# A change to a kernel

A Trainium2 kernel in raw Bass. Each change is traced through the code before it is run; then its result is given, and at the end why.

## The inputs

From the reference program:

~~~python
D_MODEL = 1024
BATCH = 1
SEQ = 512
DEPTH = 1
HEAD_DIM = 64
A_HEADS = 6
A_BRANCHES = ((128, 1), (512, 4), (2048, 16))
B_HEADS = 4
B_KEY_DIM = 32
B_VAL_DIM = 64
B_GATE_RANK = 16
B_GATE_TAU = 16.0
B_CHUNK = 16
C_HEADS = 6
C_BLOCK = 256
C_TOPK = 3
C_QCHUNK = 16
REL_BUCKETS = 32
REL_MAX_DIST = 2048
D_FF = 4 * D_MODEL
EPS = 1e-6
NEG_INF = -1e30
A_WIDTH = A_HEADS * HEAD_DIM
B_QK = B_HEADS * B_KEY_DIM
B_WIDTH = B_HEADS * B_VAL_DIM
C_WIDTH = C_HEADS * HEAD_DIM
MIX_WIDTH = A_WIDTH + B_WIDTH + C_WIDTH
IN_SIZES = (A_WIDTH, A_WIDTH, A_WIDTH, B_QK, B_QK, B_WIDTH, B_WIDTH, B_GATE_RANK, C_WIDTH, C_WIDTH, C_WIDTH)
IN_WIDTH = sum(IN_SIZES)
DEPTH_2 = 2
CTX_LEN = 256
GRID_W = 64
FOURIER_GROUPS = 4
FOURIER_GD = 64
FOURIER_W = FOURIER_GROUPS * FOURIER_GD
ATT_HEADS = 8
ATT_KV_HEADS = 2
ATT_GROUP = ATT_HEADS // ATT_KV_HEADS
ATT_W = ATT_HEADS * HEAD_DIM
ATT_KV_W = ATT_KV_HEADS * HEAD_DIM
HG_HEADS = 4
HG_DK = 64
HG_DV = 64
HG_W = HG_HEADS * HG_DK
def setup_inputs(seed=0):
    out = dict(first_inputs(seed))
    for name, value in second_inputs(seed + 1).items():
        if name != "x":
            out[name + "_2"] = value
    return out
def setup_inputs(seed=0):
    import zlib
    import numpy as np
    out = dict(_drawn_inputs(seed))
    spreads = {}
    factors = {'norm1_w': 2.951,
     'gla_b_a': 3.081,
     'gla_norm_w': 6.65,
     'q_norm_2': 8.0,
     'k_norm_2': 8.0,
     'hg_norm_2': 7.691,
     'final_norm_2': 2.707}
    for name, (base, spread) in spreads.items():
        noise = np.random.default_rng([zlib.crc32(name.encode()), seed]).standard_normal(out[name].shape)
        drawn = base * np.exp(spread * noise) if base else spread * noise
        out[name] = __import__('jax').numpy.asarray(drawn.astype(out[name].dtype))
    for name, factor in factors.items():
        out[name] = (out[name] * factor).astype(out[name].dtype)
    return out
~~~

## The kernel

This version passes the check below. Parts that the changes do not touch are left out, as marked.

~~~python
import math
from contextlib import ExitStack
import numpy as np
import concourse.bass as bass
from concourse import mybir
F32 = mybir.dt.float32
F32R = mybir.dt.float32r
I32 = mybir.dt.int32
ALU = mybir.AluOpType
ACT = mybir.ActivationFunctionType
AX = mybir.AxisListType
P = 128
D = 1024
KT = D // P
SEQ = 512
CTX = 256
TOK = SEQ + CTX
# ... lines 18 to 21 left out
PW = 256
# ... lines 23 to 30 left out
LAYERS = 2
# ... lines 32 to 36 left out
CH = 32
LAG = 6
COLS = {}
for _name, _n in (("norm1", 8), ("norm2", 8), ("final1", 8), ("final2", 8), ("gla_b", 1), ("gla_norm", 2),
                  ("qn", 2), ("kn", 2), ("hgn", 2), ("lb", 8), ("b_ada", 96), ("c", 16), ("sel", 8)):
    COLS[_name] = (sum(n for _, n in COLS.values()), _n)
NCOLS = sum(n for _, n in COLS.values())
def w_panels():
# ... lines 45 to 58 left out
    phases["out1"] = [t_panel("w_out", i * PW, PW, "resid", 2 * i, "x") for i in range(4)]
# ... lines 60 to 63 left out
    for l in range(LAYERS):
# ... lines 65 to 77 left out
        for g in range(3):
# ... lines 79 to 85 left out
            phases[f"ff2_{l}_{g}"] = q
    return phases
def panel_places():
    places, size = {}, {}
    for name, panels in w_panels().items():
        for w, row, kt, c0, ncol, _ in panels:
            places[w, row, c0] = (size.get(w, 0), kt, ncol)
            size[w] = size.get(w, 0) + P * kt * ncol
# ... lines 94 to 112 left out
def blocks_kernel(nc, dram, out_t):
# ... lines 114 to 121 left out
    ada_until = {"in1": (2, ADA_IN_FIRST), "out1": (1, 16), "ff1_0": (1, 24), "ff1_1": (1, ADA_BOTH), "ff2_0_0": (2, 40), "ff2_0_1": (2, len(ada))}
    for name in order:
        where[name] = []
        every, until = ada_until.get(name, (1, 0))
# ... lines 126 to 138 left out
    with ExitStack() as ctx:
# ... lines 140 to 143 left out
        def put(name, shape, dt=F32, offset=None):
            size = 4 * math.prod(shape[1:])
            if offset is None:
# ... lines 147 to 150 left out
        class Signal:
            def __init__(self, handle, base=0, tally=None):
                self.sem, self.base, self.tally = handle, base, [0] if tally is None else tally
# ... lines 154 to 160 left out
        x, _ = put("x", [P, KT, SEQ])
# ... lines 162 to 164 left out
        w_lo, _ = put("w_lo", [P, 2, KT, PW], F32R)
# ... lines 166 to 175 left out
        cols, _ = put("cols", [P, NCOLS])
        ident, _ = put("ident", [P, P])
        ones, _ = put("ones", [P, P])
        head_mean, _ = put("head_mean", [P, P])
        ones_r, _ = put("ones_r", [P, P], F32R)
        masks, _ = put("masks", [P, 2, CH], I32)
        reset, _ = put("reset", [P, TOK])
        mods, _ = put("mods", [P, LAYERS, 48, 2])
# ... lines 184 to 186 left out
        small, _ = put("small", [P, 160])
        lbs, _ = put("lbs", [P, LAYERS, 2, 2, 2])
# ... lines 189 to 220 left out
        def scan_room(tag, at_, H, T, att_at=None):
            room = {}
            o = at_
            def take(name, n, copies=1):
                nonlocal o
                for c in range(copies):
                    full = f"{name}{c}" if copies > 1 else name
                    room[full] = over(f"{tag}_{full}", [P, n], o)
# ... lines 229 to 243 left out
            if att_at is not None:
# ... lines 245 to 267 left out
        PS = [ctx.enter_context(nc.psum_tensor(f"PS{i}", [P, 1024], F32)) for i in range(4)]
# ... lines 269 to 286 left out
        s_adac = sem("ada_columns_turned")
# ... lines 288 to 299 left out
        v_step = sem("dve_step")
# ... lines 301 to 326 left out
        job_of = {}
# ... lines 328 to 330 left out
        for n, (i, j) in enumerate(jobs):
            job_of.setdefault(i, []).append(n)
# ... lines 333 to 348 left out
        sums_of, sums_after = {("norm", 0): PS[3], ("norm", 2): PS[0]}, {}
        norm_ends = {job_of[where[name][-1] if stream[where[name][-1]][0] != "ada" else where[name][-2]][-1]: norms
                     for name, norms in (("out1", [("norm", 1)]), ("ff1_3", [("norm", 3), ("final", 0)]),
                                         ("out2_0", [("norm", 4)]), ("ff2_0_2", [("norm", 5)]),
                                         ("out2_1", [("norm", 6)]), ("ff2_1_2", [("norm", 7)]))}
        turn_of, owner = 0, {}
        for n, (i, j) in enumerate(jobs):
            slot_of.append(turn_of % (2 if stream[i][0].startswith("w_in2") else 4))
            before_in.append(owner.get(slot_of[-1]))
            owner[slot_of[-1]] = n
            turn_of = slot_of[-1] + 1
            for st in norm_ends.get(n, ()):
                sums_of[st] = PS[turn_of % 4]
                sums_after[st] = owner.pop(turn_of % 4)
                turn_of += 1
        def slot(n):
            return PS[slot_of[n]]
        closed_by = {mains[rank[i] + 1]: i for i in opening}
        halves_until = {i: n + 1 for n, i in enumerate(sorted(opening)) if stream[i][0] == "w_in_values"}
        def opened_of(i):
            return job_of[mains[rank[i] + 1]][0:4 if stream[i][0] == "w_in_values" else 2]
# ... lines 370 to 380 left out
        def _(sp):
# ... lines 382 to 384 left out
            for n, panel in enumerate(stream):
                if n == 1:
                    for dst, name in ((onehot, "onehot"), (rel, "rel"), (bias_add, "bias_add"), (ident, "ident"),
# ... lines 388 to 397 left out
                if n in third_of_in2:
                    l = third_of_in2[n]
                    sp.wait_ge(s_acc.sem, s_acc.at(job_of[where[f"in2_{l}"][0]][0]))
# ... lines 401 to 419 left out
                if panel[0] == "ada":
                    _, l, i = panel
                    src = dram[f"w_ada_{l}"][i * PW * D:(i + 1) * PW * D].rearrange("(p k n) -> p k n", p=P, k=KT)
                    sp.dma_start(raw[:, n % 3], src).then_inc(s_raw[n % 3].sem, 16)
                else:
                    w, row, kt, c0, ncol, _ = panel
# ... lines 426 to 429 left out
        def made(kind, i, name):
            if kind == "norm":
                parts = 2 if i in (4, 5) else 1
                return {"root": parts, "done": KT * (i == 7), "squared": KT, "summed": 1,
                        "added": KT - 2}.get(name, KT * parts * (i != 7))
            if kind == "final":
                return {"squared": KT, "added": KT - 2}.get(name, 1)
            if kind == "scan":
                return {"zps": i == 0, "z": i == 0, "keys": 4 * (i > 0), "f": 4 * (i > 0), "cleared": 1 + (i > 0)}.get(name, 1 if i == 0 else 4)
            if kind == "read":
                return {"means": 2, "root": 2, "product": 2, "written": int(i == 0)}.get(name, 1)
            if kind == "mix":
                return KT
            if kind == "att":
# ... lines 444 to 446 left out
                return {"scores": units, "max": units, "negated": 0 if i else 2 * n,
                        "diag": 0 if i else 2 * n, "turned": 2 * len(plan["steps"]), "biased": 0 if i else 2 * len(plan["steps"]), "exp": 2 * len(plan["steps"]),
                        "values": len(plan["steps"]), "added": 2 * (len(plan["steps"]) - (2 if i else 1) * n), "shift": int(i > 0),
                        "rounded": sum(len(g["rounds"]) for g in plan["groups"]), "strip": 16 * 12 * (i == 0)}.get(name, n)
            if kind == "four":
                nt = NX if i == LAYERS - 1 else NT
                return {"feat": nt, "f_tok": nt}.get(name, 2)
            if kind == "early":
                units, n = len(att2[i]["units"]), len(att2[i]["groups"])
                return {"swapped": 1, "k_copied": 1, "cleared": 2, "rounded": 8, "scores": units, "max": units,
                        "negated": n, "rows": 1, "floored": 4}.get(name, 5)
        def local(stage, name):
            kind, i = stage
            if (kind, name) not in stage_sems:
                stage_sems[kind, name] = sem(f"{kind}_{name}")
# ... lines 462 to 492 left out
            v.wait_ge(sqd.sem, sqd.at(k + 1))
            own = span(parts)
            total_ = square_in(st, 0)[:, own]
            nc.vector.tensor_tensor(total_, total_, square_in(st, k)[:, own], ALU.add).then_inc(added.sem, 1)
            v.wait_ge(added.sem, added.up())
        def norm_pe(p, st, parts):
            sqd, summed, added = (local(st, s) for s in ("squared", "summed", "added"))
            if st in sums_after:
                sem_, count_ = freed[sums_after[st]]
                p.wait_ge(sem_.sem, count_)
            p.wait_ge(added.sem, added.at(KT - 2))
            for k in (0, KT - 1):
                p.wait_ge(sqd.sem, sqd.at(k + 1))
                for src, own, dst, c in parts_of(parts):
                    mm = p.matmul(sums_of[st][:, dst], ones[:], square_in(st, k)[:, dst], start=k == 0, stop=k == KT - 1)
            mm.then_inc(summed.sem, 1)
        def norm_act(a, st, parts, vec, then=None):
            summed, scaled, high, root = (local(st, s) for s in ("summed", "scaled", "high", "root"))
            if st == ("norm", 0):
                nc.scalar.preload_act_table_set("natural_log_exp_and_others")
                for k in range(KT):
                    norm_square(a, st, parts, k)
            if st == ("norm", 0):
                act_split(a, 0)
            a.wait_ge(summed.sem, summed.at(1))
            to = final_root if st == ("final", 0) else rstd
            for src, own, dst, c in parts_of(parts):
                nc.scalar.activation(to[:, dst], sums_of[st][:, dst], ACT.Ln, bias=eps_sq if st == ("norm", 3) else eps,
                                     scale=1.0 / D).then_inc(a_step.sem, 1)
                a.wait_ge(a_step.sem, a_step.up())
                nc.scalar.activation(to[:, dst], to[:, dst], ACT.Exp, scale=-0.5).then_inc(root.sem, 1)
                a.wait_ge(root.sem, root.up())
            if vec is None:
                return
            for n, (src, own, dst, c) in enumerate(parts_of(parts)):
                for k in range(KT):
                    a.wait_ge(scaled.sem, scaled.at(KT * n + k + 1))
                    nc.scalar.activation(a_hi[:, k, dst], tmp[:, k % 2, dst], ACT.Identity, bias=vec(k, c)[1]).then_inc(high.sem, 1)
                    a.wait_ge(high.sem, high.up())
                    if n == 0 and k == 1 and then is not None:
                        act_split(a, rank[where[then][0]] + 1)
                    if n == 1:
                        yield
        def norm_dve(v, st, parts, vec):
            scaled, high, low = (local(st, s) for s in ("scaled", "high", "low"))
            root = local(st, "root")
            turns = [(n, part, k) for n, part in enumerate(parts_of(parts)) for k in range(KT)]
            def lower(n, part, k):
                src, own, dst, c = part
                if st == ("norm", 3) and k == KT - 3:
                    v.wait_ge(local(("final", 0), "summed").sem, local(("final", 0), "summed").at(1))
                v.wait_ge(high.sem, high.at(KT * n + k + 1))
                nc.vector.scalar_tensor_tensor(a_lo[:, k, dst], tmp[:, k % 2, dst], vec(k, c)[1],
                                                    a_hi[:, k, dst].bitcast(F32), ALU.add, ALU.subtract).then_inc(low.sem, 1)
                v.wait_ge(low.sem, low.up())
            for m, (n, part, k) in enumerate(turns):
                src, own, dst, c = part
                v.wait_ge(root.sem, root.at(n + 1))
                nc.vector.scalar_tensor_tensor(tmp[:, k % 2, dst], src[:, k, own], vec(k, c)[0],
                                                    rstd[:, dst], ALU.mult, ALU.mult).then_inc(scaled.sem, 1)
                v.wait_ge(scaled.sem, scaled.up())
                if m:
                    lower(*turns[m - 1])
            lower(*turns[-1])
        def final_dve(v, st, name):
            root = local(st, "root")
            v.wait_ge(root.sem, root.at(1))
            for k in range(KT):
                done = local(st, "done") if st[0] == "norm" else v_step
                r = rstd if st[0] == "norm" else final_root
                nc.vector.scalar_tensor_tensor(x[:, k, :], x[:, k, :], col(name, k), r[:, 0:SEQ],
                                                    ALU.mult, ALU.mult).then_inc(done.sem, 1)
                v.wait_ge(done.sem, done.up())
        def operand(i):
            return (hid_hi, hid_lo) if stream[i][0].startswith(("w_ff2", "w_down")) else (a_hi, a_lo)
        hid_jobs = {}
        count = 0
        for i in mains:
            if any(j[2] in ("relu2", "up") for j in stream[i][5]):
                count += len(stream[i][5])
# ... lines 573 to 578 stand in the diff
            if name in norm:
                return local(("norm", norm[name]), "low")
            if name.startswith("out"):
                return mixed(name)
            return None
        def pass_tick(beside, n=1):
            for _ in range(n):
                if beside is not None:
                    next(beside, None)
        def gemm_pe(p, name, norms=(), beside=None):
            for i in where[name]:
                if i in summed:
                    continue
                if i in ada_rank:
                    ada_pe(p, i)
                    continue
                p.wait_ge(s_raw[i % 3].sem, 16 * (i // 3 + 1))
                w, row, kt, c0, ncol, _ = stream[i]
                m = rank[i]
                hi, lo = compact(w_hi, m % 2, kt, ncol), compact(w_lo, m % 2, kt, ncol)
                b_hi, b_lo = operand(i)
                p.wait_ge(s_lo.sem, m + 1)
                def product(n, k, only=None):
                    kind, idx, writer, tile, parts = jobs[n][1]
                    ps = slot(n)
                    if b_hi is hid_hi and n == job_of[i][0]:
                        hidden = local(("hid", 0), "low")
                        p.wait_ge(hidden.sem, hidden.at(hid_jobs[i] - kt + k + 1))
                    for t, (wv, av) in enumerate(((hi, b_hi), (hi, b_lo), (lo, b_hi))):
                        first, last = k == 0 and t == 0, k == kt - 1 and t == 2
                        for src, own, dst, c in parts_of(only or parts):
                            mm = p.matmul(ps[:, dst], wv[:, k, idx * P:(idx + 1) * P], av[:, k, dst],
                                          start=first, stop=last)
                    if k == kt - 1 and only in (None, last_part):
                        mm.then_inc(s_acc.sem, 1)
                    if only in (None, "x"):
                        pass_tick(beside)
                def half_product(n, part):
                    ps, idx = slot(n), jobs[n][1][1]
                    place = (m if i in opening else m - 1 + part) % 2
                    both = [compact(buf, place, kt, ncol) for buf in (w_hi, w_lo)]
                    for k in range(kt):
                        for t, (wv, av) in enumerate(((both[0], b_hi), (both[0], b_lo), (both[1], b_hi))):
                            mm = p.matmul(ps[:, 0:ncol], av[:, kt * part + k, idx * P:(idx + 1) * P], wv[:, k, :],
                                          start=part == 0 and k == 0 and t == 0, stop=part == 1 and k == kt - 1 and t == 2)
                    pass_tick(beside)
                    return mm
                def slot_free(n):
                    if before_in[n] is not None:
                        sem_, count_ = freed[before_in[n]]
                        p.wait_ge(sem_.sem, count_)
                if i in opening:
                    for n in opened_of(i):
                        slot_free(n)
                        mm = half_product(n, 0)
                    if name == "in1":
                        mm.then_inc(s_half.sem, 1)
                    continue
                if jobs[job_of[i][0]][1][0] == "tok":
                    for n in job_of[i]:
                        if n not in opened_of(closed_by[i]):
                            slot_free(n)
                            half_product(n, 0)
                        half_product(n, 1).then_inc(s_acc.sem, 1)
# ... lines 643 to 648 stand in the diff
                    for k in range(kt):
                        p.wait_ge(rising.sem, rising.at(k + 1))
                        for n in job_of[i]:
                            product(n, k)
                elif rising is not None:
                    parts = jobs[job_of[i][0]][1][4]
                    sides = "cx" if name == "in2_0" else parts
                    last_part = sides[-1]
                    for n in job_of[i]:
                        slot_free(n)
                    for turn, side in enumerate(sides):
                        ready = local(("norm", 2), "low") if name == "in2_0" and side == "c" else rising
                        at_ = KT * turn if ready is rising and name != "in2_0" else 0
                        for k in range(kt):
                            p.wait_ge(ready.sem, ready.at(at_ + k + 1))
                            for n in job_of[i]:
                                product(n, k, side)
                elif name == "in2_1" and i == where[name][1]:
                    last_part = "c"
                    for n in job_of[i]:
                        slot_free(n)
                        for k in range(kt):
                            product(n, k, "x")
                        for k in range(kt):
                            p.wait_ge(arriving(name).sem, arriving(name).at(KT + k + 1))
                            product(n, k, "c")
                else:
                    for n in job_of[i]:
                        slot_free(n)
                        for k in range(kt):
                            product(n, k)
            for norm in norms:
                norm_pe(p, *norm)
            if any(i in ada_rank for i in where[name]):
                ada_end_pe(p, name)
            if beside is not None:
                run(beside)
        ADA_ROWS, ADA_COLS = PS[2][:, 512:512 + PW], PS[3][:, 512:528]
        ada_left = [0]
        def ada_turn(p, g):
            o = COLS["sel"][0]
            p.wait_ge(s_adar.sem, s_adar.at(g + 1))
            if g >= 1:
                p.wait_ge(s_adao.sem, s_adao.at(g))
            for m in range(PW // P):
                mm = p.matmul(ADA_COLS[:, 8 * m:8 * m + 8], ada_rows[:, m * P:(m + 1) * P], cols[:, o:o + 8],
                              start=True, stop=True)
            mm.then_inc(s_adac.sem, 1)
        def ada_pe(p, i):
            n = ada_rank[i]
            g, q = divmod(n, 4)
            if g > ada_left[0]:
                ada_turn(p, g - 1)
                ada_left[0] = g
            p.wait_ge(s_raw[i % 3].sem, s_raw[i % 3].at(16 * (i // 3 + 1)))
            if n == 0:
                p.wait_ge(s_setup_a.sem, 1)
            if g >= 1 and q == 0:
                p.wait_ge(s_adar.sem, s_adar.at(g))
            for k in range(KT):
                j = k % 4
                mm = p.matmul(ADA_ROWS[32 * j:32 * j + 32, :], silu_c[:, k, 6 - 2 * q:38 - 2 * q], raw[:, i % 3, k, :],
                              start=q == 0 and k < 4, stop=q == 3 and k >= 4)
            mm.then_inc(s_ada.sem, 1)
        def ada_end_pe(p, name):
            g = max(ada_rank[i] for i in where[name] if i in ada_rank) // 4
            ada_turn(p, g)
            ada_left[0] = g + 1
        def ada_act(a, i):
            g, q = divmod(ada_rank[i], 4)
            if q < 3:
                return
            a.wait_ge(s_ada.sem, s_ada.at(4 * g + 4))
            if g >= 1:
                a.wait_ge(s_adac.sem, s_adac.at(g))
            nc.scalar.activation(ada_rows[:], ADA_ROWS, ACT.Copy).then_inc(s_adar.sem, 1)
        def ada_dve(v, i):
            g, q = divmod(ada_rank[i], 4)
            if q < 3:
                return
            _, la, c = stream[i]
            v.wait_ge(s_adac.sem, s_adac.at(g + 1))
            t = 2 * (c - 3)
            o = COLS["b_ada"][0] + la * 48 + t
            for m in range(2):
                tell = s_adao if m == 1 else v_step
                bias_ = cols[:, o:o + 8].rearrange("p (q m) -> p q m", m=2)[:, :, m:m + 1].to_broadcast([P, 4, 2])
                nc.vector.tensor_tensor(mods[:, la, t:t + 8, :].rearrange("p (q m) c -> p q m c", m=2)[:, :, m, :],
                                        ADA_COLS[:, 8 * m:8 * m + 8].rearrange("p (q c) -> p q c", c=2), bias_, ALU.add).then_inc(tell.sem, 1)
                v.wait_ge(tell.sem, tell.up() if m == 0 else s_adao.at(g + 1))
        def ada_sums_dve(v, i):
            n = summed[i]
            _, la, c0 = stream[i]
# ... lines 742 to 756 left out
        def act_split(a, m):
# ... lines 758 to 760 left out
            w, row, kt, c0, ncol, _ = stream[i]
            a.wait_ge(s_raw[i % 3].sem, s_raw[i % 3].at(16 * (i // 3 + 1)))
            if m >= 2:
# ... lines 764 to 766 left out
                else:
                    done = job_of[mains[m - 1] if before in opening else before][-1]
# ... lines 769 to 771 left out
        later_split = [rank[where[name][0]] for name in ("out1", "out2_0", "out2_1")]
        def gemm_act(a, name, norms=(), beside=None, context=None):
# ... lines 774 to 776 left out
            for i in where[name]:
# ... lines 778 to 785 left out
                for n in job_of.get(i, ()):
                    kind, idx, writer, tile, parts = jobs[n][1]
                    ps = slot(n)
# ... lines 789 to 796 left out
                    if context is not None:
                        pass_tick(context, 1 if n == job_of[i][0] and i == where[name][0] else 0 if i == where[name][0] else KT)
# ... lines 799 to 801 left out
                    if writer == "proj":
# ... lines 803 to 809 left out
                        nc.scalar.activation(dst, ps[:, span(parts)], ACT.Silu if gate else ACT.Copy, scale=scale).then_inc(s_fa.sem, 1)
# ... lines 811 to 813 left out
                    elif writer == "tok":
                        dst = (tok1 if first_block else tok2)[:, idx, tile:tile + ncol]
                        nc.scalar.activation(dst, ps[:, 0:ncol], ACT.Copy).then_inc(s_fa.sem, 1)
                        a.wait_ge(s_fa.sem, s_fa.up())
                    elif writer == "gate":
                        if hid_count(n) > 0:
                            a.wait_ge(s_relu.sem, s_relu.at(hid_count(n)))
                        nc.scalar.activation(sq[:, tile % 2, span(parts)], ps[:, span(parts)], ACT.Silu).then_inc(s_silu.sem, 1)
# ... lines 822 to 827 left out
            if beside is not None:
# ... lines 829 to 836 left out
        relu_base = sum(1 for _, j in jobs if j[2] == "relu2")
        def hid_count(n):
            return relu_base + max(0, silu_index[n] - 1)
        def gemm_dve(v, name, l=0, norms=()):
            late = None
            for i in where[name] + [None]:
                if late is not None and (i is None or i in ada_rank):
                    ada_dve(v, late)
                    late = None
                if i is None:
# ... lines 847 to 853 left out
                for n in job_of.get(i, ()):
# ... lines 855 to 861 left out
                    ps = slot(n)
                    pp = parts_of(parts)
                    sp_ = span(parts)
                    if writer.startswith("resid"):
                        for q, (dst, own, src, c) in enumerate(pp):
                            tell = s_fd if q == len(pp) - 1 else v_step
                            if writer == "resid":
                                nc.vector.tensor_tensor(dst[:, tile, own], ps[:, src], dst[:, tile, own], ALU.add).then_inc(tell.sem, 1)
                                v.wait_ge(tell.sem, tell.up())
                            else:
                                o = (16 if writer == "resid_a" else 40) + tile
                                nc.vector.scalar_tensor_tensor(dst[:, tile, own], ps[:, src], mods[:, l, o, c:c + 1],
# ... lines 874 to 878 left out
                    if writer == "relu2":
                        nc.vector.tensor_scalar(sq[:, 0, sp_], ps[:, sp_], 0.0, None, ALU.max).then_inc(v_step.sem, 1)
# ... lines 881 to 883 left out
                    else:
                        if silu_index[n - 2] + 1 > 0:
                            v.wait_ge(s_silu.sem, s_silu.at(silu_index[n - 2] + 1))
                        nc.vector.tensor_tensor(tmp[:, h % 2, sp_], ps[:, sp_], sq[:, tile % 2, sp_], ALU.mult).then_inc(s_relu.sem, 1)
# ... lines 888 to 892 left out
        def run(stage):
            for _ in stage:
                pass
        def attention_plan(which, l=0):
# ... lines 897 to 957 left out
            for s in range(len(steps) + 1):
                for k in (2 * s + 1, 2 * s + 2):
                    for u in units_at.get(k, []):
# ... lines 961 to 967 left out
        def scores_ps(plan, u):
            if u < plan["end_unit"][0]:
                return PS[u % 4 // 2][:, 512 * (u % 2):512 * (u % 2) + 512]
            return PS[1][:, 512:1024]
        def turned_ps(n):
            return PS[0][:, 512 * (n % 2):512 * (n % 2) + 512]
        def values_ps(plan, g):
            half = 0 if plan["causal"] else g % 2
            return PS[1][:, 512 * half:512 * half + 512]
        def sums_ps(plan, g):
            half = 1 if plan["causal"] else (g + 1) % 2
            return PS[1][:, 512 * half:512 * half + 512]
# ... lines 980 to 1002 left out
        def att_pe(p, st, plan, end=1.0):
# ... lines 1004 to 1006 left out
            def bank_free(key):
                before = plan["bank"][key]
                if before is None:
# ... lines 1010 to 1014 left out
            def scores(u):
# ... lines 1016 to 1024 left out
                ps = scores_ps(plan, u)
# ... lines 1026 to 1029 left out
                p.matmul(ps[:, 0:n], hd["q_r"][:, c:c + P], hd["k_r"][:, k0:k0 + n], start=True, stop=True).then_inc(S("scores").sem, 1)
            def turned(s):
# ... lines 1032 to 1043 left out
                for h in range(2):
                    ps = turned_ps(2 * s + h)
# ... lines 1046 to 1049 left out
                    if causal:
                        mm = p.matmul(ps[:, lo:n], ones_r[:], bdiag1[g % 2][:, h, lo:n], start=False, stop=True)
                    else:
                        r0 = 64 * (g % 2) + 32 * h
                        mm = p.matmul(ps[:, lo:n], ones_r[r0:r0 + grp["nq"], :], shift[r0:r0 + grp["nq"], g // 2, lo:n],
# ... lines 1055 to 1103 left out
        def att_dve(v, st, plan, end=1.0):
# ... lines 1105 to 1107 left out
            def maximum(u):
# ... lines 1109 to 1113 left out
                ps = scores_ps(plan, u)
# ... lines 1115 to 1117 left out
                nc.vector.tensor_tensor_reduce(junk[:, 0:n], ps[:, 0:n], strips[:, head % 4, SEQ - n:SEQ],
# ... lines 1119 to 1122 left out
            def biases(s):
                g, j, first, last = steps[s]
                lo, n = P * j, P * groups[g]["nq"]
                for h in range(2):
                    ps = turned_ps(2 * s + h)[:, lo:n]
                    head = groups[g]["heads"][h]["strip"]
                    v.wait_ge(S("turned").sem, S("turned").at(2 * s + h + 1))
                    nc.vector.tensor_tensor(ps, ps, strips[:, head % 4, SEQ - (n - lo):SEQ][:, ::-1], ALU.add).then_inc(S("biased").sem, 1)
# ... lines 1131 to 1250 left out
        class Scan:
# ... lines 1252 to 1268 left out
            def buf(self, name, u=0, n=None):
                return self.room[name][:, u * self.T:u * self.T + (self.T if n is None else n)]
# ... lines 1271 to 1288 left out
        def bank(i):
            return PS[2 + i // 2][:, 512 * (i % 2):512 * (i % 2) + 512]
# ... lines 1291 to 1297 left out
        def scan_dve(v, st, ss):
# ... lines 1299 to 1301 left out
            def step(n, k):
# ... lines 1303 to 1374 left out
                if k == 7:
# ... lines 1376 to 1382 left out
                    for r in range(s.R):
# ... lines 1384 to 1386 left out
                        if tell is v_step:
                            v_step.up()
                if k in (8, 9):
# ... lines 1390 to 1399 left out
                    for i in range((k - 8) * m, min(len(links), (k - 7) * m)):
# ... lines 1401 to 1404 left out
                        if tell is v_step:
                            v.wait_ge(v_step.sem, v_step.up())
                if k == 11:
                    v.wait_ge(S("outputs").sem, S("outputs").at(n + 1))
                    for w in range(s.R // 2):
                        dst = s.out(u + w)[:, 0:s.own].rearrange("p (t j c) -> p j t c", j=4, c=CH)
                        for j in range(4):
# ... lines 1412 to 1417 left out
                            if tell is v_step:
# ... lines 1419 to 1429 left out
            for k in range(READ_TICKS):
                if k >= 3:
# ... lines 1432 to 1440 left out
                    if tell is v_step:
                        v_step.up()
                yield (ticks + k + 1) / (ticks + READ_TICKS)
        def scan_act(a, st, ss):
# ... lines 1445 to 1447 left out
            def step(n, k):
# ... lines 1449 to 1491 left out
                if k == 7:
# ... lines 1493 to 1495 left out
                    nc.scalar.activation(s.room["k_tok"][:], PS[3][:, 0:s.T], ACT.Copy).then_inc(S("k_tok").sem, 1)
# ... lines 1497 to 1504 left out
            for k in range(READ_TICKS):
# ... lines 1506 to 1512 left out
                if k in (1, 2):
# ... lines 1514 to 1516 left out
                    nc.scalar.activation(w, PS[2 + h][:, 0:own], ACT.Ln, bias=eps).then_inc(a_step.sem, 1)
# ... lines 1518 to 1522 left out
        def scan_pe(p, st, ss):
# ... lines 1524 to 1526 left out
            def step(n, k):
# ... lines 1528 to 1559 left out
                if k == 7:
# ... lines 1561 to 1563 left out
                    for t in range(s.nt):
                        mm = p.transpose(PS[3][:, P * t:P * t + P], room["ko"][:, P * t:P * t + P], ident[:])
# ... lines 1566 to 1619 left out
            for k in range(READ_TICKS):
                if k == 1:
                    p.wait_ge(R("squared").sem, R("squared").at(1))
                    for h in range(2):
                        for lo in range(0, own, 512):
                            hi = min(own, lo + 512)
                            mm = p.matmul(PS[2 + h][:, lo:hi], head_mean[:], s.room["qb" if h == 0 else "kb"][:, lo:hi], start=True, stop=True)
# ... lines 1627 to 1666 left out
        def four_pe(p, st, l):
# ... lines 1668 to 1672 left out
            for t in range(NT):
                if t < nt:
                    if t >= 2:
                        p.wait_ge(S("f_tok").sem, S("f_tok").at(t - 1))
                    for h in range(2):
                        mm = p.matmul(PS[t % 2][:, h * 256:(h + 1) * 256], proj[:, h, t * P:(t + 1) * P], f_feat[:],
# ... lines 1679 to 1682 left out
            for h in range(2):
                for c in range(2):
                    for t in range(NX):
                        mm = p.matmul(PS[h][:, 0:SEQ], f_tok[:, t, 256 * h + P * c:256 * h + P * c + P],
                                      f_tab[:, 4 * c + t, :], start=c == 0 and t == 0, stop=c == 1 and t == NX - 1)
                if nt > NX:
                    for c in range(2):
                        for t in range(2):
                            mm = p.matmul(PS[h][:, SEQ:TOK], f_tok[:, NX + t, 256 * h + P * c:256 * h + P * c + P],
# ... lines 1692 to 1696 left out
            for m in range(2):
                for lo in range(0, n, 512):
                    hi = min(n, lo + 512)
                    for h in range(2):
                        mm = p.matmul(PS[m][:, lo:hi], w_four[:, h, m * P:(m + 1) * P], f_z[:, h, lo:hi],
# ... lines 1702 to 1705 left out
        def four_act(a, st, l):
# ... lines 1707 to 1709 left out
            for t in range(NT):
                if t < nt:
                    a.wait_ge(S("feat").sem, S("feat").at(t + 1))
                    nc.scalar.activation(f_tok[:, t, :], PS[t % 2][:, 0:512], ACT.Copy).then_inc(S("f_tok").sem, 1)
                yield four_pos(t)
            for h in range(2):
                a.wait_ge(S("z").sem, S("z").at(h + 1))
                nc.scalar.activation(f_z[:, h, 0:n], PS[h][:, 0:n], ACT.Copy).then_inc(S("f_z").sem, 1)
# ... lines 1718 to 1721 left out
            for m in range(2):
                a.wait_ge(S("mixed").sem, S("mixed").at(m + 1))
                nc.scalar.activation(proj[:, m, 0:n], PS[m][:, 0:n], ACT.Copy).then_inc(S("mixed_out").sem, 1)
# ... lines 1725 to 1737 left out
        def first_of_second_keys(l):
            return min(u for u, (g, _, _, _) in enumerate(att2[l]["units"]) if att2[l]["groups"][g]["tile"] >= 4)
# ... lines 1740 to 1748 left out
        def early_pe(p, l):
            S = lambda n: local(("early", l), n)
            plan = att2[l]
            for tick in range(early_ticks(l)):
                for j, tile in enumerate(ROPE_TILES):
                    n = rope_cols(j, l)
                    if tick == ROPE_AT[j] + 2:
# ... lines 1756 to 1760 left out
                        for lo in range(0, n, 512):
                            hi = min(n, lo + 512)
                            mm = p.matmul(PS[2][:, lo:hi], head_mean[:], r_sq[:, lo:hi], start=True, stop=True)
                        mm.then_inc(S("means").sem, 1)
                    if tick == ROPE_AT[j] + 5:
# ... lines 1766 to 1768 left out
                        p.matmul(PS[2][:, 0:SEQ], turn[:], proj[:, tile, 0:SEQ], start=True, stop=True).then_inc(S("quarter").sem, 1)
                if tick == SWAP_AT:
                    p.wait_ge(S("rotated").sem, S("rotated").at(2))
                    for lo, hi in ((0, 512), (512, TOK)):
                        mm = p.matmul(PS[2][:, lo:hi], swap[:], proj[:, 6, lo:hi], start=True, stop=True)
                    mm.then_inc(S("swapped").sem, 1)
                u = unit_at(tick, l)
                if u is not None:
                    g, _, i, part = plan["units"][u]
# ... lines 1778 to 1784 left out
                    for h in range(2):
                        mm = p.matmul(PS[3][:, 512 * h:512 * h + n], q_round[grp["tile"] - 2][:, c:c + P], k_round[:, h, k0:k0 + n],
                                      start=True, stop=True)
                    mm.then_inc(S("scores").sem, 1)
                if tick == early_ticks(l) - 1:
                    p.wait_ge(S("negated").sem, S("negated").at(len(plan["groups"])))
                    for g in range(len(plan["groups"])):
                        for h in range(2):
                            r0, o = 64 * (g % 2) + 32 * h, 64 + 8 * g + 4 * h
                            mm = p.matmul(PS[3][r0:r0 + 32, P * (g // 2):P * (g // 2) + P], small[:, o:o + 32], ident[:],
# ... lines 1795 to 1797 left out
        def early_act(a, l):
            S = lambda n: local(("early", l), n)
            for tick in range(early_ticks(l)):
                for j, tile in enumerate(ROPE_TILES):
# ... lines 1802 to 1806 left out
                    if tick == ROPE_AT[j] + 3:
# ... lines 1808 to 1810 left out
                        nc.scalar.activation(r_std[:, 0:n], PS[2][:, 0:n], ACT.Ln, bias=eps).then_inc(a_step.sem, 1)
# ... lines 1812 to 1818 left out
                    if tick == ROPE_AT[j] + 9:
                        if tile == 6:
                            a.wait_ge(S("swapped").sem, S("swapped").at(1))
                            nc.scalar.activation(k_swap[:], PS[2][:, 0:TOK], ACT.Copy).then_inc(S("k_copied").sem, 1)
# ... lines 1823 to 1834 left out
        def early_dve(v, l):
# ... lines 1836 to 1838 left out
            def maximum(u):
                g, _, i, part = plan["units"][u]
# ... lines 1841 to 1844 left out
                nc.vector.tensor_reduce(both[:, :, 2 * i + part], PS[3].rearrange("p (h c) -> p h c", c=512)[:, :, 0:n], AX.X,
# ... lines 1846 to 1857 left out
            for tick in range(early_ticks(l)):
                for j, tile in enumerate(ROPE_TILES):
# ... lines 1860 to 1871 left out
                    if tick == ROPE_AT[j] + 6:
                        v.wait_ge(S("quarter").sem, S("quarter").at(j + 1))
                        nc.vector.tensor_tensor(r_tmp[:], PS[2][:, 0:SEQ], r_sin[:], ALU.mult).then_inc(S("sines").sem, 1)
# ... lines 1875 to 1880 left out
                if u is not None:
                    maximum(u)
                yield
        def shift_dve(v, l):
# ... lines 1885 to 1890 left out
            rows = PS[3][:, 0:P * n].rearrange("p (g q) -> p g q", q=P).unsqueeze(2).to_broadcast([P, n, 4, P])
# ... lines 1892 to 1900 left out
        def _(pool):
            def split(i):
                w, row, kt, c0, ncol, _ = stream[i]
# ... lines 1904 to 1921 left out
        def _(p):
# ... lines 1923 to 1925 left out
            for c in range(2):
                mm = p.matmul(PS[c][0:12, 512:512 + STRIP // 2], rel[:], onehot[:, c * STRIP // 2:(c + 1) * STRIP // 2], start=True, stop=True)
# ... lines 1928 to 1932 left out
            gemm_pe(p, "out1", [(("norm", 1), "x")])
            for g in range(4):
                gemm_pe(p, f"ff1_{g}", FF1_NORMS.get(g, ()))
            for l in range(LAYERS):
# ... lines 1937 to 1941 left out
                for g in range(3):
                    gemm_pe(p, f"ff2_{l}_{g}", [(("norm", 5 + 2 * l), "xc" if l == 0 else "x")] if g == 2 else ())
            stage_end(p, "pe")
        @block.scalar
        def _(act):
# ... lines 1947 to 1971 left out
            gemm_act(a, "out1", [(("norm", 1), "x")])
            run(norm_act(a, ("norm", 1), "x", norm_plan("norm2")[1], "ff1_0"))
# ... lines 1974 to 1980 left out
            for g in range(4):
                gemm_act(a, f"ff1_{g}", FF1_NORMS.get(g, ()))
                if g == 1:
                    run(norm_act(a, ("norm", 2), *norm_plan("mod_a", 0)))
            for l in range(LAYERS):
# ... lines 1986 to 1996 left out
                for g in range(3):
                    gemm_act(a, f"ff2_{l}_{g}", [(("norm", 5 + 2 * l), "xc" if l == 0 else "x")] if g == 2 else ())
# ... lines 1999 to 2005 left out
        def _(dve):
# ... lines 2007 to 2041 left out
            for c in range(2):
                half = slice(c * STRIP // 2, (c + 1) * STRIP // 2)
                nc.vector.tensor_tensor(bias_row[:, half], PS[c][0:12, 512:512 + STRIP // 2], bias_add[:, half],
# ... lines 2045 to 2050 left out
            gemm_dve(v, "out1", norms=[(("norm", 1), "x")])
# ... lines 2052 to 2058 left out
            for g in range(4):
                gemm_dve(v, f"ff1_{g}", norms=FF1_NORMS.get(g, ()))
# ... lines 2061 to 2066 left out
            for l in range(LAYERS):
# ... lines 2068 to 2083 left out
                for g in range(3):
                    gemm_dve(v, f"ff2_{l}_{g}", l, [(("norm", 5 + 2 * l), "xc" if l == 0 else "x")] if g == 2 else ())
            final_dve(v, ("norm", 7), "final2")
            stage_end(v, "dve")
def constants():
    f = np.float32
    c = {"ident": np.eye(P, dtype=f)}
# ... lines 2091 to 2136 left out
def kernel(**inputs):
# ... lines 2138 to 2166 left out
    arrays |= {n: lay_panels(n, arrays[n]) for n in {w for w, _, _ in panel_places()}}
# ... lines 2168 to 2178 left out
~~~

## The check

Each version is built for the chip and then run in the instruction-level simulator with its race detector on. The run must end, and the outputs must be finite and agree with the reference within bounds. A version can fail by a data race, a semaphore race, a deadlock, NaN or inf, wrong values, a read of memory that it has not written, or a refusal by the build. The simulator fills memory that was never written with NaN and refuses most reads of bytes that still belong to an earlier tile. The race detector takes semaphore waits and drains, with what follows from them, as order. Queue order serves between TensorE's matmuls and transposes, except in the row-tile case below; on another engine it does not order a compute instruction's write after an earlier compute instruction's read, whatever the distance. It also counts as data races, when nothing orders them, two engines on one PSUM bank and 32-partition quadrant, reads included; two matmuls from different row tiles of one tiling mode into one bank and quadrant; and two Pool instructions in which different Q7 cores both read or both write the same 16 partitions, the cores being counted from each operand's start partition. A wait on an engine's compute instruction covers its earlier compute instructions. Most reads of SBUF or PSUM bytes last written under another tensor's name are refused, padding included.

## Change 1, to the kernel above

~~~diff
--- before.py
+++ after.py
@@ -573,6 +573,11 @@
             hid_jobs[i] = count
         def mixed(name):
             return local(("mix", ("out1", "out2_0", "out2_1").index(name)), "low")
+        FILL_AT = 896
+        FILL_BEHIND = {"in1": 14, "out1": 22, "ff1_0": 28, "ff2_0_0": 30, "in2_1": 30, "out2_0": 22, "out2_1": 22, "ff2_1_0": 30}
+        def keep_busy(p, n):
+            for _ in range(n):
+                p.matmul(PS[3][:, FILL_AT:FILL_AT + P], ident[:], ident[:], start=True, stop=True)
         AFTER_NORM = ("in1", "ff1_0", "in2_0", "ff2_0_0", "in2_1", "ff2_1_0")
         def arriving(name):
             norm = {"in1": 0, "ff1_0": 1, "in2_0": 3, "ff2_0_0": 4, "in2_1": 5, "ff2_1_0": 6}
@@ -643,6 +648,8 @@
                     continue
                 rising = arriving(name) if i == where[name][0] else None
                 last_part = None
+                if rising is not None:
+                    keep_busy(p, FILL_BEHIND.get(name, 0))
                 if rising is not None and name.startswith("out"):
                     for n in job_of[i]:
                         slot_free(n)
~~~

### Trace

1. The hunks.
- Hunk 1 adds `FILL_AT = 896`, the table `FILL_BEHIND`, and `keep_busy`: n matmuls `ident` × `ident` into `PS[3][:, 896:1024]`, start and stop both set, with no wait and no `then_inc`.
- Hunk 2 calls `keep_busy` in `gemm_pe` on the first panel of each phase that has a `rising` signal, ahead of `slot_free(n)` and of `p.wait_ge(rising...)`.

2. Place and legality. `PS[3]` is `[P, 1024]` fp32: columns 0:512 are one bank, 512:1024 a second. Columns 896:1024 are the last 128 columns of that second bank, on all four quadrants. The output is 128 columns inside one bank, fp32 operands from SBUF, output in PSUM: legal. Nothing printed needs the filler's values. The Trainium skill, "PSUM — Partial Sum Buffer", states that two engines on one bank and quadrant collide even at disjoint columns, and that a first matmul clears written-bits over the whole bank. So every user of `PS[3][:, 512:1024]` matters.

3. Which calls fill. `arriving` gives norms 0, 1, 3, 4, 5, 6 for in1, ff1_0, in2_0, ff2_0_0, in2_1, ff2_1_0 and `mixed` for the out phases. Counts: in1 14, out1 22, ff1_0 28, in2_0 0, ff2_0_0 30, in2_1 30, out2_0 22, out2_1 22, ff2_1_0 30. The last TensorE waits before the fillers are `s_raw[i % 3]` and `p.wait_ge(s_lo.sem, m + 1)`.

4. `ident`: is it loaded before the in1 fillers? It is DMAed by the sync queue at `n == 1`. Until now the printed readers are the scan transposes and `early_pe`, much later. TensorE's opening waits (lines 1923 to 1925) are left out; the `rel`/`onehot` matmul there needs the same DMA loop, so a shared wait is possible. Not decidable from the printed lines.

5. Other users of the upper bank of `PS[3]`: `ADA_COLS` (512:528), `bank(3)`, `k_tok` reads of `PS[3][:, 0:s.T]`, the read-out `PS[2 + h][:, 0:own]`, `early_pe` scores, slot 3 jobs with context columns 512:768, and two-part `sums_of` if one falls in `PS[3]`.

6. in1. `sums_of[("norm", 0)]` is `PS[3]` with parts x, columns 0:512: the lower bank. No ada turn is printed as preceding the first main panel. No conflict shown.

7. out1. `ada_end_pe` of in1 wrote `ADA_COLS`, and `ada_dve` reads it. The attention and scan stages between carry many VectorE-to-TensorE waits, which cover that read. The late scan and read-out accesses use s.T = 512 in block one, lower bank if so; the lines for `bank(3)` are left out. Open, not shown faulty.

8. ff1_0: is the last `ADA_COLS` read ordered before the fillers? `ada_until["out1"] = (1, 16)`, so out1 holds ada panels up to index 15, and the `norm_ends` expression allows an ada panel as its last entry. TensorE order at the end of `gemm_pe("out1")`:
- `norm_pe(("norm", 1))`, which waits `added.at(KT - 2)` and `sqd.at(8)`;
- `ada_end_pe`: g = 15 // 4 = 3, `ada_turn` waits `s_adar.at(4)` and `s_adao.at(3)`, writes `ADA_COLS`, increments `s_adac` to 4.
VectorE `ada_dve` for rank 15 waits `s_adac.at(4)`, reads `ADA_COLS[:, 0:8]` and `[:, 8:16]`, then increments `s_adao` to 4. So this read follows the last TensorE instruction of out1.

9. TensorE then enters ff1_0: waits `s_raw`, `s_lo >= m + 1`, then 28 fillers. On TensorE, `s_adao.at(4)` is awaited only by the turn of g = 4, later. Does `s_lo` close it? The low half follows the high half from `act_split` (the Pool `split` body is left out). In `norm_act` the split of panel `rank + 1` is issued at `k == 1`, after `scaled`; that is the second panel. The first panel, m, is therefore split earlier, within out1, before `summed` is awaited, and carries no order from VectorE's `ada_dve`. `s_raw` for this panel depends on an earlier release of the raw place, three panels back; those waits are left out, but they concern panels consumed before the turn.

10. In the passing code the first matmul of ff1_0 sits behind `rising.at(1)`, norm 1's `low`, issued by VectorE after `gemm_dve("out1")`, hence after `ada_dve`. The fillers stand ahead of that wait. TensorE writes columns 896:1024 while VectorE reads 512:528 of the same bank, all quadrants, with no semaphore between: two engines on one bank and quadrant.

11. Later phases. For ff2_0_0, norm 4 has two parts; when `sums_of[("norm", 4)]` is `PS[3]`, ScalarE's `Ln` reads columns 512:768 after `summed`, just as the fillers issue. The slot number depends on job counts left out. For out2_0 the read-out reads `PS[3][:, 0:own]`, with own up to 768, near the phase boundary. Both are possible further collisions. Written-bits: no printed accumulation group is open in that bank at a phase's first panel, since ada groups sit in `PS[2]`.

12. Semaphores: none added or moved, so counts stand and no cycle arises; nothing here can hang.

13. Weighing. The missing order at ff1_0 between the fillers and `ada_dve`'s read of `ADA_COLS` holds on every schedule, given ada panels up to 15 in out1. An unordered `ident` read at in1 would come sooner but rests on unseen lines, and would likely also be reported as a race. The forecast is a PSUM bank conflict on the upper bank of `PS[3]`, at the latest at the start of ff1_0.

Verdict before the run: it fails with a data race (chance of passing: 12 in 100).

### Result

The version failed with a data race.

~~~text
PsumBankConflict: PSUM bank conflict (core 0): DVE READ(PS3) and the earlier PE WRITE(PS3) both use PSUM bank 7, partitions 0-31, and nothing orders them: the earlier instruction is PE instruction #1408 and engine DVE is only synchronized with PE instructions through #1399.
Prior Instruction I-2912 :  PE Matmult out=[dt.float32@PS3_set+896:[[1024, 128], [1, 128]]] in=[dt.float32@ident_63_set:[[128, 128], [1, 128]], dt.float32@ident_63_set:[[128, 128], [1, 128]]] start_tensor_calc=True stop_tensor_calc=True tile_size=(128, 128) tile_position=(0, 0) 
Current Instruction I-18958 : DVE TensorTensor wait:S[ada_columns_turned]>=1 out=[dt.float32@mods_69_set+48:[[192, 128], [4, 4], [1, 2]]] in=[dt.float32@PS3_set+512:[[1024, 128], [1, 8]], dt.float32@cols_62_set+73:[[169, 128], [2, 4], [0, 2]]] op=AluOpType.add  update:S[dve_step]++1
~~~

## Trying a fix

Steps 8 to 10 found this. VectorE waits `ada_columns_turned` >= 1 and reads `PS3` from 512; PE #1408 is a filler at 896, while VectorE knows PE only through #1399. Only the group differs: count 1 means g = 0, not 3. The `sums_of` risk of step 11 is mended too.

~~~diff
--- before.py
+++ after.py
@@ -576,7 +576,11 @@
         FILL_AT = 896
         FILL_BEHIND = {"in1": 14, "out1": 22, "ff1_0": 28, "ff2_0_0": 30, "in2_1": 30, "out2_0": 22, "out2_1": 22, "ff2_1_0": 30}
-        def keep_busy(p, n):
-            for _ in range(n):
-                p.matmul(PS[3][:, FILL_AT:FILL_AT + P], ident[:], ident[:], start=True, stop=True)
+        def keep_busy(p, name):
+            if ada_left[0]:
+                p.wait_ge(s_adao.sem, s_adao.at(ada_left[0]))
+            both = {"ff2_0_0": 4, "in2_1": 5}.get(name)
+            ps = PS[2] if sums_of.get(("norm", both)) is PS[3] else PS[3]
+            for _ in range(FILL_BEHIND.get(name, 0)):
+                p.matmul(ps[:, FILL_AT:FILL_AT + P], ident[:], ident[:], start=True, stop=True)
         AFTER_NORM = ("in1", "ff1_0", "in2_0", "ff2_0_0", "in2_1", "ff2_1_0")
         def arriving(name):
@@ -650,5 +654,5 @@
                 last_part = None
                 if rising is not None:
-                    keep_busy(p, FILL_BEHIND.get(name, 0))
+                    keep_busy(p, name)
                 if rising is not None and name.startswith("out"):
                     for n in job_of[i]:
~~~

`s_adao` is raised after VectorE's second read of `ADA_COLS`, so waiting for `ada_left[0]` groups puts every filler behind the reads. The groups counted were all turned earlier in TensorE's queue, and `gemm_dve` flushes `late` within the phase, so no cycle is expected. Two-part norm sums in `PS[3]` send the fillers to `PS[2]`. The main remaining risk is out2_0, where ScalarE's read-out of `PS[3]` up to `own` may be unordered with the fillers. Chance of passing: 62 in 100.

The patched version passed the check.

The run confirms that the `s_adao` wait cures the fault; the patched version was not run on a chip. All filler counts stay; the ff1_0 fillers give up overlap with `ada_dve`. The `PS[2]` branch is not proven: the slot turns rest on left-out lines, so it may never be taken. "Only the group differs" is too narrow: steps 8 and 9 also derive wrong counts from it. The read-out feared at out2_0 brought no report.

## Why change 1 failed

The rule stands in the check's description and in the Trainium skill, "PSUM — Partial Sum Buffer": two engines on one bank and quadrant collide, even at disjoint columns.

Before the change, the printed later writers of that bank were the next `ada_turn`, behind `s_adao.at(g)`, and slot and stage matmuls of later phases, whose waits are partly left out.

On a chip (not run), overlap raises `PSUM_COLLISION` and the reader mostly gets wrong data, which would corrupt `mods`.

The trace in hindsight. The mechanism was right, and likely the phase too: if c = 15 is ada index 15, it is the last ada panel of out1 by `ada_until`, and the next fillers are those of ff1_0. Steps 5 and 10 decided it, with step 8's finding that the read follows the last TensorE instruction of out1.

The message puts c = 15 at g = 0, count 1. If c = 15 is ada index 15, step 8 is false in "g = 15 // 4 = 3", in "rank 15" and in "increments `s_adac` to 4": g comes from `ada_rank`, not the ada index. Then step 7's "`ada_end_pe` of in1 wrote `ADA_COLS`" is false too; otherwise its cover claim fails. `ada_rank` is left out, so both steps guessed. On the same condition step 8's other counts are false too: this turn waits `s_adar.at(1)` and no `s_adao`, and `ada_dve` waits `s_adac.at(1)` and raises `s_adao` to 1. So step 9's `s_adao.at(4)` at the turn of g = 4 should read `s_adao.at(1)` at the turn of g = 1. The rest of step 9 rested on left-out lines.

Step 4's `ident` doubt is settled: the patched version keeps 14 in1 fillers and passes. Of step 11's collisions, the one at out2_0 did not show, though its fillers stay in `PS[3]`. The one with norm 4's sums stays untested, since the patch would send those fillers to `PS[2]`.

To carry over. When filler matmuls are added into unused columns of a PSUM tensor, list every other engine's access to that whole bank on the 32-partition quadrants that the fillers write, and check that semaphore waits or drains, with what follows from them, order each such access and the fillers, above all where the fillers issue ahead of the phase's first data wait.
